# A change to a kernel

A Trainium2 kernel in raw Bass. Each change is traced through the code before it is run; then its result is given, and at the end why.

## The inputs

From the reference program:

~~~python
D_MODEL = 1024
BATCH = 1
SEQ = 256
DEPTH = 2
HEAD_DIM = 64
DIFF_W = (D_MODEL * 3 // 8)
DELTA_W = (D_MODEL * 3 // 8)
CONV_CH = D_MODEL - DIFF_W - DELTA_W
DIFF_HEADS = DIFF_W // HEAD_DIM
DIFF_DIM = HEAD_DIM // 2
DELTA_HEADS = DELTA_W // HEAD_DIM
CONV_WIDTH = 31
SHORT_CONV = 3
CHUNK = 64
Q_BLOCK = 128
D_FF = 4 * D_MODEL
IN_W = 2 * CONV_CH + 3 * DIFF_W + 4 * DELTA_W + 4 * DELTA_HEADS
NORM_EPS = 1e-6
GRID_W = 64
CTX_LEN = 256
N_MIXERS = 2
N_MLA_LAYERS = (DEPTH + N_MIXERS - 1) // N_MIXERS
N_POOL_LAYERS = DEPTH // N_MIXERS
MLA_HEADS = 8
QK_NOPE_DIM = 128
QK_ROPE_DIM = 64
V_HEAD_DIM = 128
Q_LORA_RANK = 384
KV_LORA_RANK = 256
MLA_IN_DIM = Q_LORA_RANK + KV_LORA_RANK + QK_ROPE_DIM
ROPE_THETA = 10000.0
POOL_WINDOWS = (2, 4, 8, 16)
N_POOL_GROUPS = 4
POOL_GROUP_DIM = D_MODEL // N_POOL_GROUPS
PEER_HEADS = 8
PEER_N_KEYS = 128
PEER_N_EXPERTS = PEER_N_KEYS * PEER_N_KEYS
PEER_QUERY_DIM = 256
PEER_HALF = PEER_QUERY_DIM // 2
PEER_TOPK = 16
def setup_inputs(seed=0):
    out = dict(first_inputs(seed))
    for name, value in second_inputs(seed + 1).items():
        if name != "x":
            out[name + "_2"] = value
    return out
def setup_inputs(seed=0):
    import zlib
    import numpy as np
    out = dict(_drawn_inputs(seed))
    spreads = {}
    factors = {'conv_ln_b': 4.242,
     'ctx_2': 8.0,
     'c_ctx_2': 6.676,
     'b_mod_2': 3.368,
     'mla_w_in_2': 2.962,
     'mla_q_norm_2': 8.0,
     'mla_kv_norm_2': 8.0,
     'mla_w_uq_2': 5.65,
     'mla_w_ukv_2': 2.893,
     'mla_w_o_2': 2.788,
     'pool_scale_2': 5.185}
    for name, (base, spread) in spreads.items():
        noise = np.random.default_rng([zlib.crc32(name.encode()), seed]).standard_normal(out[name].shape)
        drawn = base * np.exp(spread * noise) if base else spread * noise
        out[name] = jnp.asarray(drawn.astype(out[name].dtype))
    for name, factor in factors.items():
        out[name] = (out[name] * factor).astype(out[name].dtype)
    return out
~~~

## The kernel

This version passes the check below. Parts that the changes do not touch are left out, as marked.

~~~python
from contextlib import ExitStack
import math
import numpy as np
import concourse.bass as bass
from concourse import mybir
F32 = mybir.dt.float32
F32R = mybir.dt.float32r
U32 = mybir.dt.uint32
BF16 = mybir.dt.bfloat16
ALU = mybir.AluOpType
ACT = mybir.ActivationFunctionType
AX = mybir.AxisListType
P = 128
S = 256
TB = S // P
D = 1024
KT = D // P
# ... lines 18 to 29 left out
RING = 4
SLOT = 2048
# ... lines 32 to 58 left out
class Stream:
    def __init__(self):
        self.base, self.before, self.prior = {}, {}, {}
# ... lines 62 to 83 left out
    def ring(self, seg, pos):
        return (pos + (seg[:5] == "early") + FF_RING * (seg == "ff")) % RING
    def loaded(self, seg, pos, lay=None):
        r = self.ring(seg, pos)
        n = 16 * (self.before[seg][r] + pos // RING + 1)
        return n if lay is None else lay * (16 * self.per_layer[r]) + n
# ... lines 90 to 92 left out
STREAM = Stream()
# ... lines 94 to 106 left out
        self.filled = ctx.enter_context(nc.semaphore(f"{name}_bank_filled"))
# ... lines 108 to 112 left out
    def give(self, pe, key, it=None):
        i = self.at[key]
        assert i == self.next["pe"] % self.n, (key, i, self.next["pe"])
        self.next["pe"] += 1
        if i >= NBANK:
            w = self.who[i - NBANK]
            pe.wait_ge(self.read[w], self._at(it, self.total[w], self.nth[i - NBANK]))
        return i % NBANK
# ... lines 121 to 126 left out
    def evac(self, eng, key, it=None):
        i = self.at[key]
        w = self.who[i]
        eng.wait_ge(self.read[w], self._at(it, self.total[w], self.nth[i]))
# ... lines 131 to 171 left out
        self.sem, self.per, self.name = ctx.enter_context(nc.semaphore(name)), per, name
# ... lines 173 to 177 left out
    def __init__(self, eng, sem, per, it=None):
        self.eng, self.sem, self.per, self.it, self.n = eng, sem, per, it, 0
# ... lines 180 to 274 left out
def plan_memory(nc, ctx, k):
    start = -(-nc.sbuf_base // 32) * 32
    ring = ctx.enter_context(nc.sbuf_tensor("ring", [P, RING * SLOT], F32))
# ... lines 278 to 281 left out
    k.ring = [ring[:, i * SLOT:(i + 1) * SLOT] for i in range(RING)]
    ring_r = k.alias("ring_r", -RING * SLOT, RING * SLOT)
    k.ring_r = [ring_r[:, i * SLOT:(i + 1) * SLOT] for i in range(RING)]
    k.x = a.take(TB, D)
    k.hT_r = shaped(k.alias("hT_r", a.off, KT * S)[:, :], KT, S)
    k.hT = a.take(KT, S)
    k.stat = a.take(16)
    k.zero = a.take(64).bitcast(BF16)
    k.zero_row = a.take(256).bitcast(BF16)
# ... lines 291 to 372 left out
class Release:
# ... lines 374 to 377 left out
    def pay(self, ins):
        if self.owed:
            ins.then_inc(self.k.weights_used, self.owed)
            self.owed = 0
def slot(k, pe, seg, pos, lay=None):
    r = STREAM.ring(seg, pos)
    pe.wait_ge(k.weights_loaded[r], STREAM.loaded(seg, pos, lay))
    return k.ring[r]
def pe_transpose_x(k, pe, J, key, lay, n, rel=None):
# ... lines 387 to 400 left out
def pe_clear(k, pe, rel=None):
# ... lines 402 to 407 left out
def dve_mix_low(k, v, lay, i):
    r = STREAM.ring("mix", 2 + i)
    v.wait_ge(k.w_high_ready, mix_split(lay, i))
    v.tensor_tensor(k.ring_r[r], k.ring[r], k.mix_high[i].bitcast(F32), ALU.subtract).then_inc(k.w_low_ready, 1)
def act_mix_high(k, a, lay, i):
    r = STREAM.ring("mix", 2 + i)
    a.wait_ge(k.weights_loaded[r], STREAM.loaded("mix", 2 + i, lay))
    a.activation(k.mix_high[i], k.ring[r], ACT.Copy).then_inc(k.w_high_ready, 1)
def pe_layer(k, pe, lay):
    J, c, ps, rel = k.J1, k.c, k.psum, Release(k)
# ... lines 418 to 424 left out
        for kt in range(KT):
# ... lines 426 to 433 left out
    def project(i, key):
        if i in SPLIT_MIX:
            pe.wait_ge(k.w_low_ready, mix_split(lay, i))
# ... lines 437 to 440 left out
        for half in range(1 if key == ("s", 4) else 2):
            for kt in range(KT):
                to, cols = ps[b][:, half * S:(half + 1) * S], slice(half * 1024 + kt * P, half * 1024 + (kt + 1) * P)
# ... lines 444 to 518 left out
        for kt in range(part * KT // 2, (part + 1) * KT // 2):
# ... lines 520 to 629 left out
    def out_kt(kt, tbs=range(TB)):
# ... lines 631 to 704 left out
        for kt in range(KT):
# ... lines 706 to 709 left out
        for kt in range(KT):
# ... lines 711 to 728 left out
        for kk in range(2 if i == 0 else 1):
# ... lines 730 to 734 left out
    ps = k.psum
# ... lines 736 to 738 left out
        for kt in range(KT):
# ... lines 740 to 788 left out
        for kk in range(2):
# ... lines 790 to 820 left out
def dve_halves(k, v, X):
    def u_low(u, j):
        v.wait_ge(X.u_high, j)
        v.tensor_tensor(X.ring_r[u][:, 0:D], X.ring[u][:, 0:D], X.uh[u % 2].bitcast(F32), ALU.subtract).then_inc(X.u_split, 1)
    def v_low(u, j):
        v.wait_ge(X.v_high, j)
        v.tensor_tensor(X.ring_r[u][:, D:SLOT], X.ring[u][:, D:SLOT], X.vh[u % 2].bitcast(F32), ALU.subtract).then_inc(X.v_split, 1)
    return u_low, v_low
def dve_experts(k, v, seg, n, X, lay, factor, static=False, squared=False, aside=None):
    base, chain0 = X.base(lay), lay * 2 * n
    u_low, v_low = dve_halves(k, v, X)
    def weight(i, u, j, count):
        if squared:
            v.wait_ge(X.squared, j)
            v.tensor_tensor(X.gl[u % 2], X.g[u % 2], X.gh[u % 2].bitcast(F32), ALU.subtract).then_inc(X.weighted, 1)
# ... lines 836 to 841 left out
        v.tensor_tensor(X.gl[u % 2], X.g[u % 2], X.gh[u % 2].bitcast(F32), ALU.subtract).then_inc(X.weighted, 1)
# ... lines 843 to 865 left out
def late_down(k, eng, l, t):
    if t < 2:
        eng.wait_ge(k.weights_used, STREAM.used(f"exp{l}", EXP_SLOTS - 2 + t))
    elif t % 2:
        eng.wait_ge(k.weights_used, STREAM.used(f"late{l}", (t - 2) // 2))
    else:
        eng.wait_ge(k.late_down, l * HALF_SLOTS + (t - 2) // 2 + 1)
def dve_late(k, v, X, l):
    for t in range(EARLY):
# ... lines 875 to 881 left out
        v.tensor_tensor(k.ring_r[r][:, w], k.ring[r][:, w], X.late_vh[t % 4].bitcast(F32), ALU.subtract).then_inc(k.late_split, 1)
        v.wait_ge(k.late_g_high, j)
        v.tensor_tensor(X.gl[t % 2], g, X.gh[t % 2].bitcast(F32), ALU.subtract).then_inc(k.late_weighted, 1)
def act_late(k, a, X, l):
    def v_high(t):
        r, half = t // 2 % RING, t % 2
        if half == 0:
            a.wait_ge(k.weights_loaded[r], STREAM.loaded(f"late{l}", t // 2))
# ... lines 890 to 893 left out
        a.activation(X.late_vh[t % 4], k.ring[r][:, half * D:(half + 1) * D], ACT.Copy).then_inc(k.late_v_high, 1)
    v_high(0)
    v_high(1)
    for t in range(EARLY):
        late_down(k, a, l, t)
        a.wait_ge(k.late_g, l * EARLY + t + 1)
        a.activation(X.gh[t % 2], X.late_g[t % 2], ACT.Copy).then_inc(k.late_g_high, 1)
        if t + 2 < EARLY:
            v_high(t + 2)
def dve_layer(k, v, sd, lay):
    J, c, ps = k.J1, k.c, k.psum
# ... lines 905 to 916 left out
    v.wait_ge(k.w_high_ready, lay * MIX_SPLITS + 1)
    v.tensor_tensor(k.mix_h[1], k.hT, k.mix_h[0].bitcast(F32), ALU.subtract).then_inc(k.w_low_ready, 1)
# ... lines 919 to 943 left out
    v.tensor_tensor(k.ekd[:, :, :], k.gsum_c[:, :, 12:24], k.gsum_c[:, :, 0:12], ALU.subtract).then_inc(k.gc_ready.sem, 1)
# ... lines 945 to 954 left out
    def decays(gs):
        for g in gs:
# ... lines 957 to 959 left out
            v.tensor_tensor(E, shaped(ps[b][:, 0:BLOCKS], GH, CHUNK), bc(k.gsum_c[:, tb, dr * GH:dr * GH + GH].unsqueeze(2), GH, CHUNK),
                            ALU.subtract).then_inc(J.read["dve"], 1)
# ... lines 962 to 1011 left out
    def score(m_):
        b = J.take(v, "dve", ("sc", m_), lay)
        v.scalar_tensor_tensor(k.prob[:, m_, :, :], k.dist[:, :, :], slopes[m_ // 2], shaped(ps[b][:, :], TB, S),
                               ALU.mult, ALU.subtract).then_inc(J.read["dve"], 1)
# ... lines 1016 to 1048 left out
    for name, to, E in (("kk", k.A, k.EB), ("qk", k.AQT, k.AQT)):
# ... lines 1050 to 1063 left out
    v.tensor_tensor(k.TT[:, :, :], mask("eye", MATS), k.DT[:, :, :], ALU.subtract).then_inc(k.P0_ready.sem, 1)
# ... lines 1065 to 1081 left out
    for lv in range(len(LEVELS)):
# ... lines 1083 to 1087 left out
        for g in range(GRP):
            if lv < last:
                accumulate(("ty", lv, g), k.T, g, ALU.subtract)
            accumulate(("tyt", lv, g), k.TT, g, ALU.subtract)
# ... lines 1092 to 1100 left out
    for n in range(4):
# ... lines 1102 to 1104 left out
        if n:
            J.evac(v, ("ao", n - 1), lay)
            b = J.take(v, "dve", ("qs", n), lay)
            for dr, (tb, par) in enumerate(where):
                rows = slice(par * 64, par * 64 + 64)
# ... lines 1110 to 1112 left out
        if n < 3:
            for dr, (tb, par) in enumerate(where):
                b = J.take(v, "dve", ("kv", n, dr), lay)
                for p in range(PAIRS):
                    for hp in range(2):
                        rows = slice(hp * 64, hp * 64 + 64)
# ... lines 1119 to 1126 left out
        if n >= 2:
            for dr, (tb, par) in enumerate(where):
                rows = slice(par * 64, par * 64 + 64)
# ... lines 1130 to 1132 left out
        for dr, (tb, par) in enumerate(where):
            rows = slice(par * 64, par * 64 + 64)
# ... lines 1135 to 1145 left out
    for i in range(2):
        n = 2 if i == 0 else 1
        b = J.take(v, "dve", ("yx", i), lay)
        v.scalar_tensor_tensor(k.hT[:, 5 + 2 * i:5 + 2 * i + n, :], shaped(ps[b][:, 0:n * S], n, S), k.vec[:, V_DN:V_DN + 1],
# ... lines 1150 to 1155 left out
    for i in range(4):
        wait(k.h_high, i + 1)
        b = J.take(v, "dve", ("h2", i), lay)
        for kk in range(2):
            kt = 2 * i + kk
            m = v.scalar_tensor_tensor(k.hT_r[:, kt, :], ps[b][:, kk * S:(kk + 1) * S], k.vec[:, V_MLP + kt:V_MLP + kt + 1],
                                       k.FF.hh[:, kt, :].bitcast(F32), ALU.mult, ALU.subtract)
# ... lines 1163 to 1168 left out
    def modulation(i, u):
        if u < MOD_CHUNKS:
            v.wait_ge(k.mod_loaded[u], i * 16 + lay * (16 * KT) + 16)
            for ctx in range(2 if u == 0 and lay == 0 else 1):
                to = 0 if ctx else 1 + u
                n = u + (u > 0) + ctx if lay == 0 else u
                v.wait_ge(k.mod_added, i * per + (MOD_END[lay] - (KT - 1) * per - 2 * per + n + 1))
                v.scalar_tensor_tensor(k.mod_sum[:, to, :], k.mod_in[u], k.cs[:, bass.ds(i + 8 * ctx, 1)], k.mod_sum[:, to, :],
# ... lines 1177 to 1192 left out
def act_evac_h(k, a, J, key, col, lay):
    for i in (0, 2):
        b = J.take(a, "act", (key, i), lay)
        for kk in range(2):
            kt = 2 * i + kk
            m = a.activation(k.hT[:, kt, :], k.psum[b][:, kk * S:(kk + 1) * S], ACT.Copy, scale=k.vec[:, col + kt:col + kt + 1])
# ... lines 1199 to 1207 left out
def act_evac_mod(k, a, J, key, lay, c0, c1):
    b = J.take(a, "act", key, lay if key == "mod" else None)
    a.activation(k.mod_raw[:, lay, c0:c1], k.psum[b][:, 0:c1 - c0], ACT.Copy).then_inc(J.read["act"], 1)
def act_layer(k, a, lay):
    J, ps = k.J1, k.psum
# ... lines 1213 to 1227 left out
    a.activation(k.mix_h[0], k.hT, ACT.Copy).then_inc(k.w_high_ready, 1)
    act_mix_high(k, a, lay, 0)
    act_mix_high(k, a, lay, 1)
    def copy(key, dst, n, func=ACT.Copy, **kw):
        b = J.take(a, "act", key, lay)
        a.activation(dst, n(ps[b]) if callable(n) else ps[b][:, 0:n], func, **kw).then_inc(J.read["act"], 1)
    for tb in range(TB):
        b = J.take(a, "act", ("bd", tb), lay)
        sa.done(a.activation(k.ba[:, tb, :], ps[b][:, 0:24], ACT.Copy))
        a.activation(k.dv[:, tb, :], ps[b][:, 24:BD], ACT.Copy).then_inc(J.read["act"], 1)
# ... lines 1238 to 1268 left out
    def heads(i):
        b = J.take(a, "act", ("d", i), lay)
        for kk in range(2):
            t = 2 * i + kk
            m = a.activation(k.qkd[:, t, :], ps[b][:, kk * S:(kk + 1) * S], ACT.Copy, scale=DD ** -0.5 if t < 3 else 1.0)
# ... lines 1274 to 1290 left out
    def out_head(h):
        b = J.take(a, "act", ("av", h), lay)
        for qb in range(TB):
            m = a.activation(k.od[:, qb, h * HD:(h + 1) * HD], ps[b][:, qb * HD:(qb + 1) * HD], ACT.Copy,
# ... lines 1295 to 1313 left out
    for lv in range(len(LEVELS)):
        for g in range(GRP):
            stack(("y", lv, g), k.Y, g)
        if lv == 0:
            for i in range(2):
                n = 2 if i == 0 else 1
                copy(("yd", i), k.hT[:, 2 + 2 * i:2 + 2 * i + n, :], lambda t, n=n: shaped(t[:, 0:n * S], n, S), scale=k.sub[:, :])
# ... lines 1321 to 1327 left out
    a.activation(k.hT[:, 0:2, :], k.cxc[:, :, :], ACT.Silu).then_inc(k.conv_out.sem, 1)
# ... lines 1329 to 1341 left out
    for i in range(4):
        b = J.peek(a, ("h2", i), lay)
        for kk in range(2):
            kt = 2 * i + kk
            m = a.activation(k.FF.hh[:, kt, :], ps[b][:, kk * S:(kk + 1) * S], ACT.Copy, scale=k.vec[:, V_MLP + kt:V_MLP + kt + 1])
# ... lines 1347 to 1352 left out
def act_halves(k, a, seg, X, slay):
    def u_high(u, more, j=None):
        a.wait_ge(k.weights_loaded[STREAM.ring(seg, u)], STREAM.loaded(seg, u, slay) + more)
        if j is not None:
            a.wait_ge(X.up, j)
        a.activation(X.uh[u % 2], X.ring[u][:, 0:D], ACT.Copy).then_inc(X.u_high, 1)
    def v_high(u, used=None):
        if used is not None:
            a.wait_ge(k.weights_used, used)
        a.activation(X.vh[u % 2], X.ring[u][:, D:SLOT], ACT.Copy).then_inc(X.v_high, 1)
    return u_high, v_high
def act_experts(k, a, seg, n, X, lay, func, static=False, squared=False):
    base = X.base(lay)
    slay = None if static else lay
    first = STREAM.used(seg, 0, slay)
    u_high, v_high = act_halves(k, a, seg, X, slay)
    def tile(i, u, last=False):
# ... lines 1370 to 1372 left out
        if squared:
# ... lines 1374 to 1376 left out
            a.activation(X.gh[u % 2], X.g[u % 2], ACT.Copy).then_inc(X.squared, 1)
# ... lines 1378 to 1391 left out
def pool_layer(k, p, lay):
    J, c = k.J1, k.c
    sp = Steps(p, k.pool_step, POOL_STEPS, lay)
    wait = lambda sig, n=None: p.wait_ge(sig.sem, sig.at(n, lay))
    def rstd(first, second, to, sig):
        sp.link(p.tensor_scalar(to, first, second, k.eps6, ALU.add, ALU.add))
        p.tensor_tensor(to, to, k.minus_half, ALU.pow).then_inc(sig.sem, 1)
# ... lines 1399 to 1435 left out
def sp_layers(k, sp):
    w = k.dram["w1"]
    def load(r, g):
        sp.dma_start(k.ring[r], w[bass.ds(g, 1)].rearrange("a p n -> (a p) n")).then_inc(k.weights_loaded[r], 16)
    def used(pos, lay, seg="mix"):
        sp.wait_ge(k.weights_used, STREAM.used(seg, pos, lay))
# ... lines 1442 to 1446 left out
    for lay in range(DEPTH):
# ... lines 1448 to 1451 left out
        for j in range(RING):
            used(STREAM.prior[("ff", 0, j)], lay)
            load(STREAM.ring("ff", j), base + (MIX_SLOTS + j))
# ... lines 1455 to 1458 left out
        with sp.Fori(0, FF_SLOTS // 4 - 1) as i:
            for u in range(4):
                sp.wait_ge(k.weights_used, STREAM.used("ff", u, lay) + i * 4)
                load(STREAM.ring("ff", u), base + i * 4 + (MIX_SLOTS + 4 + u))
# ... lines 1463 to 1466 left out
        for n in range(FF_SLOTS - RING, FF_SLOTS):
            used(n, lay, "ff")
            load(STREAM.ring("ff", n), base + (LAYER_SLOTS + STREAM.ring("ff", n)))
# ... lines 1470 to 1485 left out
FULL_ROWS, PART_COLS = 4, 4
FULL = FULL_ROWS * TOPK
CANDS = FULL + (TOPK - FULL_ROWS) * PART_COLS
SPLIT_QUERIES = range(1, 7)
LOW_BEFORE = {1: (4, 5), 2: (6,)}
SPLIT_MIX = (0, 1, 2, 3, 9)
# ... lines 1492 to 1497 stand in the diff
    return "act" if i % 2 == 0 else "dve"
def mla_jobs():
    j = [("mod1", "act")] + [(("ct", i), both(i)) for i in range(4)] + [(("xt", i), both(i)) for i in range(4)]
    j += [(("zq", i), "act") for i in range(3)] + [(("zk", 0), "act"), ("sq", "act"), (("zk", 1), "act"), ("zr", "act")]
    j += [("sk", "act"), ("rk", "dve")]
    j += [(("uq", i), "act") for i in range(6)]
    j += [(("rq", i), "dve") for i in range(2)]
    j += [(("uk", i), both(i)) for i in range(MH)]
    j += [(("uv", i), both(i)) for i in range(8)]
# ... lines 1507 to 1513 left out
def peer_jobs():
    j = [(("xt", i), both(i)) for i in range(4)]
    j += [(("q", 0), "act")]
    for h in range(1, PH):
        j += [(("q", h), "act"), (("s", h - 1), "act")]
    j += [(("eu", 0), "act"), (("s", PH - 1), "act")]
    j += [(("eu", t), "act") for t in range(1, EARLY_SELECT - 1)]
    j += [(("rt", i), "act") for i in range(2)] + [(("eu", EARLY_SELECT - 1), "act")]
    j += [(("g", i), "act") for i in range(2)]
    return j
# ... lines 1524 to 1531 stand in the diff
    k.hot = [shaped(b.take(1024), 2, 4, P)]
    k.rT = b.take(3, S)
    b.take(SPLIT - (b.off - k.late))
    k.vec2 = b.take(YCOLS)
    k.mod = b.take(2, 48)
# ... lines 1537 to 1571 left out
    k.gbc, k.lng, k.lnb, k.diag = n.take(D), n.take(D), n.take(D), n.take(8, P)
    k.ptmp = [k.diag.rearrange("p a b -> p (a b)")[:, i * 512:(i + 1) * 512] for i in range(2)]
# ... lines 1574 to 1585 left out
    k.gsum = r.take(TB, PH // 2)
    k.sel = r.take(TB, 3, PH, TOPK)
    k.early = r.take(EARLY_SELECT, S)
    k.early2 = [k.sb[:, k.late + KT * S + i * S:k.late + KT * S + (i + 1) * S] for i in range(3)]
    k.early2.append(k.sb[:, k.exp_at + 3 * S:k.exp_at + 4 * S])
    high = lambda name, at, n: k.alias(name, at, n)[:, :]
# ... lines 1592 to 1597 stand in the diff
    k.zp = q.take(KT, LZ)
    k.za = [q.take(2, LZ) for _ in range(2)]
    k.pooled = q.take(KT, S)
    k.LZ = LZ
    k.inv_count = q.take(len(WINDOWS), S)
def pe_transpose(k, pe, J, key, src, it=None, ready=None, at=None, warm=False):
# ... lines 1604 to 1615 left out
def pe_row(k, pe, J, sig, it=None):
    pe.wait_ge(k.diag_ready.sem, sig)
    for i in range(2):
        b = J.give(pe, (("g", i)), it)
        pe.matmul(k.psum[b][:, :], k.c["ones"], k.diag[:, 4 * i:4 * i + 4, :], start=True, stop=True).then_inc(J.filled, 1)
def pe_out(k, pe, seg, pos0, src):
    for s in range(4):
        w = slot(k, pe, seg, pos0 + s)
# ... lines 1624 to 1632 left out
    pe.matmul(k.psum[0][:, 0:64], k.zero[:, :], k.zero_row[:, 0:64], start=True, stop=True).then_inc(k.y2_acc.sem, 1)
def pe_three(pe, out, left, right, start, stop):
    parts = ((left[0], right[0]), (left[0], right[1]), (left[1], right[0]))
    for i, (l, r) in enumerate(parts):
        m = pe.matmul(out, l, r, start=start and i == 0, stop=stop and i == 2)
    return m
def pe_out_three(k, pe, seg, pos0, src, w_high, done):
    for s in range(4):
        w = k.ring_r[STREAM.ring(seg, pos0 + s)]
        pe.wait_ge(k.w_low_ready, MLA_FIRST + done + s + 1)
        for tb in range(TB):
            for kk in range(2):
                kt = 2 * s + kk
                for half in range(2):
                    cols = slice(kk * D + half * 512, kk * D + (half + 1) * 512)
                    m = pe_three(pe, k.psum[4 + 2 * tb + half][:, :], [t[:, tb * P:(tb + 1) * P] for t in src(kt)],
# ... lines 1649 to 1652 left out
    pe.matmul(k.psum[0][:, 0:64], k.zero[:, :], k.zero_row[:, 0:64], start=True, stop=True).then_inc(k.y2_acc.sem, 1)
def pe_mla(k, pe):
    J, c, ps = k.J2, k.c, k.psum
# ... lines 1656 to 1658 left out
    pe_transpose(k, pe, J, "xt", k.x, None, k.x_done, lambda tb: k.x_done.at(2 * tb + 2, DEPTH - 1))
    J.evac(pe, ("xt", 2))
    J.evac(pe, ("xt", 3))
    rel = Release(k)
    for t, key in enumerate([("zq", 0), ("zq", 1), ("zq", 2), ("zk", 0), ("zk", 1), "zr"]):
        if t == 4:
            pe.wait_ge(k.z_squares, 1)
            b = J.give(pe, "sq")
            for i in range(3):
                m = pe.matmul(ps[b][:, 0:S], c["ones"], k.zsq[:, i, :], start=i == 0, stop=i == 2)
                rel.pay(m) if i == 0 else None
            m.then_inc(J.filled, 1)
        w = slot(k, pe, "mla", t // 2)
        n = S if t < 3 else TOK
        b = J.give(pe, key)
        for kt in range(KT):
            m = pe.matmul(ps[b][:, 0:n], w[:, (t % 2) * D + kt * P:(t % 2) * D + (kt + 1) * P], k.hc[:, kt, 0:n],
                          start=kt == 0, stop=kt == KT - 1)
            if kt == 0:
                rel.pay(m)
# ... lines 1679 to 1683 left out
    for i in range(2):
        m = pe.matmul(ps[b][:, :], c["ones"], k.zksq[:, i, :], start=i == 0, stop=i == 1)
        rel.pay(m) if i == 0 else None
# ... lines 1687 to 1691 left out
    for i in range(6):
        b = J.give(pe, ("uq", i))
        for kk in range(2):
            t = 2 * i + kk
            w = slot(k, pe, "mla", 3 + t // 5)
            if t % 5 == 0 and t:
                rel.owe()
            for kt in range(3):
                m = pe.matmul(ps[b][:, kk * S:(kk + 1) * S], w[:, (t % 5) * 384 + kt * P:(t % 5) * 384 + (kt + 1) * P],
                              k.zq[:, kt, :], start=kt == 0, stop=kt == 2)
                if kt == 0:
                    rel.pay(m)
# ... lines 1704 to 1706 left out
    for i in range(2):
        b = J.give(pe, ("rq", i))
        for kk in range(2):
            m = pe.matmul(ps[b][:, kk * S:(kk + 1) * S], c["rot"], k.qr[:, 2 * i + kk, :], start=True, stop=True)
            rel.pay(m)
        m.then_inc(J.filled, 1)
    pe.wait_ge(k.w_low_ready, MLA_FIRST + 2)
    hi, lo = k.mla_high[6], k.ring_r[STREAM.ring("mla", 6)]
    for h in range(MH):
        b = J.give(pe, ("uk", h))
        for kt in range(2):
            cols = slice(h * 256 + kt * P, h * 256 + (kt + 1) * P)
            m = pe_three(pe, ps[b][:, :], (hi[:, cols], lo[:, cols]), (k.kv_high[:, kt, :], k.kv_low[:, kt, :]), kt == 0, kt == 1)
        m.then_inc(J.filled, 1)
    rel.owe()
    pe.wait_ge(k.w_low_ready, MLA_FIRST + 3)
    hi, lo = k.mla_high[7], k.ring_r[STREAM.ring("mla", 7)]
    for i in range(8):
        tok, half = slice(i // 2 * P, (i // 2 + 1) * P), i % 2
        b = J.give(pe, ("uv", i))
        for kt in range(2):
            cols = slice(kt * D + half * 512, kt * D + (half + 1) * 512)
            m = pe_three(pe, ps[b][:, :], (k.kv_high[:, kt, tok], k.kv_low[:, kt, tok]), (hi[:, cols], lo[:, cols]), kt == 0, kt == 1)
            rel.pay(m) if kt == 0 else None
# ... lines 1731 to 1735 left out
    def score_pair(n):
        for i in (n, n + 1):
# ... lines 1738 to 1741 left out
            rel.pay(m)
        for i in (n, n + 1):
            h, qb = unit(i)
            rows = slice((h % 2) * ROPE, (h % 2 + 1) * ROPE)
# ... lines 1746 to 1769 left out
    pe_row(k, pe, J, 1)
# ... lines 1771 to 1774 left out
def pe_peer(k, pe, l):
    J, c, ps = k.J3, k.c, k.psum
    if l:
        pe_warm(k, pe, (k.J4.at[("g", 1)] + 1) % NBANK, WARM_BLOCK[0])
    pe_transpose(k, pe, J, "xt", k.x, l, k.x2_done, lambda tb: k.x2_done.at(4 * l + tb + 1), warm=l == 1)
    J.evac(pe, ("xt", 2), l)
    J.evac(pe, ("xt", 3), l)
    rel = Release(k)
    def query(h):
        r = STREAM.ring(f"qk{l}", h)
        if h in SPLIT_QUERIES:
            pe.wait_ge(k.w_low_ready, query_split(l, h) + l + 1)
        else:
            pe.wait_ge(k.weights_loaded[r], STREAM.loaded(f"qk{l}", h))
        b = J.give(pe, ("q", h), l)
        for kk in range(2):
            for kt in range(KT):
                to, w = ps[b][:, kk * S:(kk + 1) * S], slice(kk * D + kt * P, kk * D + (kt + 1) * P)
                if h in SPLIT_QUERIES:
                    m = pe_three(pe, to, (k.q_high[query_high(h)][:, w], k.ring_r[r][:, w]), (k.PX.hh[:, kt, :], k.h_low[:, kt, :]),
                                 kt == 0, kt == KT - 1)
                else:
                    m = pe.matmul(to, k.ring[r][:, w], k.hT[:, kt, :], start=kt == 0, stop=kt == KT - 1)
                rel.pay(m) if kt == 0 else None
        m.then_inc(J.filled, 1)
        rel.owe()
    def score(h):
        J.evac(pe, ("q", h), l)
        b = J.give(pe, ("s", h), l)
        for tb in range(TB):
            for a in range(2):
                hh = 2 * h + a
                m = pe.matmul(ps[b][:, (2 * tb + a) * P:(2 * tb + a + 1) * P], k.qT[:, hh, tb * P:(tb + 1) * P],
                              k.keys[:, hh * P:(hh + 1) * P], start=True, stop=True)
                rel.pay(m)
        m.then_inc(J.filled, 1)
    def early_up(t):
        w = slot(k, pe, f"early{l}", t // 2)
        b = J.give(pe, ("eu", t), l)
        for kt in range(KT):
            m = pe.matmul(ps[b][:, 0:S], w[:, (t % 2) * D + kt * P:(t % 2) * D + (kt + 1) * P], k.hT[:, kt, :],
                          start=kt == 0, stop=kt == KT - 1)
            rel.pay(m) if kt == 0 else None
# ... lines 1818 to 1829 left out
    for i, (arr, n) in enumerate(((0, 2), (2, 1))):
# ... lines 1831 to 1833 left out
        for a in range(n):
            for tb in range(TB):
                m = pe.transpose(ps[b][:, a * S + tb * P:a * S + (tb + 1) * P],
                                 k.sel[:, tb, arr + a, :, :].rearrange("p h k -> p (h k)"), c["ident"])
                rel.pay(m)
# ... lines 1839 to 1842 left out
    for g in range(W_GROUPS):
# ... lines 1844 to 1853 left out
        if part == 0:
            w = slot(k, pe, f"early{l}", t // 2)
            if e >= 4:
                pe.wait_ge(k.up_read, l * EARLY_BUILD + e - 3)
        for kt in (2 * part, 2 * part + 1):
            m = pe.matmul(ps[b][:, 0:S], w[:, (t % 2) * D + kt * P:(t % 2) * D + (kt + 1) * P], k.hT[:, kt, :],
                          start=kt == 0, stop=kt == KT - 1)
            rel.pay(m) if kt == 0 else None
# ... lines 1862 to 1865 left out
    def first_up():
        X = k.PX
# ... lines 1868 to 1870 left out
        hi, lo = (lambda kt: X.uh[0][:, kt * P:(kt + 1) * P]), (lambda kt: X.ring_r[0][:, kt * P:(kt + 1) * P])
        for kt in range(KT):
            for w in (hi, lo):
                m = pe.matmul(ps[0][:, 0:S], w(kt), X.hh[:, kt, :], start=(kt, w) == (0, hi), stop=False)
                rel.pay(m)
        for kt in range(KT):
# ... lines 1877 to 1883 left out
    pe_experts(k, pe, EXP_SLOTS, k.PX, l, k.y_exp, first_up, l, lambda: pe_row(k, pe, J, 2 * l + 2, l))
def pe_pool(k, pe):
    J, ps = k.J4, k.psum
    pe_warm(k, pe, (k.J3.at[("g", 1)] + 1) % NBANK, WARM_BLOCK[0])
    pe_transpose(k, pe, J, "xt", k.x, None, k.x2_done, lambda tb: k.x2_done.at(2 + tb + 1), warm=True)
    J.evac(pe, ("xt", 2))
# ... lines 1890 to 1906 stand in the diff
            for kt in range(2):
                o = (g * 4 + dt * 2 + kt) * P
                m = pe.matmul(ps[b][:, dt * S:(dt + 1) * S], w[:, o:o + P], k.pooled[:, 2 * g + kt, :], start=kt == 0, stop=kt == 1)
# ... lines 1910 to 1923 stand in the diff
    for i in range(4):
        if J.who[J.at[(key, i)]] != who:
            continue
        b = J.take(eng, who, (key, i), it)
        for kk in range(2):
            kt = 2 * i + kk
# ... lines 1930 to 1935 left out
def dve_diag(k, v, col, n):
    v.tensor_tensor(k.diag[:, :, :], bc(k.c["ident"].unsqueeze(1), KT, P), bc(col.unsqueeze(2), KT, P), ALU.mult)\
     .then_inc(k.diag_ready.sem, 1)
def dve_post_norm(k, v, sd, J, n, acc, at, it=None):
    J.evac(v, ("g", 1), it)
    def normalise(tb):
        v.wait_ge(k.ln_rstd.sem, k.ln_rstd.at(2 * n + tb + 1))
        v.tensor_scalar(k.x[:, tb, :], k.x[:, tb, :], k.mv[:, tb, 0:1], k.stat[:, 12 + tb:13 + tb], ALU.subtract, ALU.mult)\
# ... lines 1944 to 1956 left out
    if n == 3:
        v.wait_ge(k.ln_loaded, 32 * (n + 1))
        v.wait_ge(k.ln_var.sem, k.ln_var.at(2 * n + 2))
        for tb in range(TB):
            sd.done(v.scalar_tensor_tensor(k.x[:, tb, :], k.x[:, tb, :], k.mv[:, tb, 0:1], k.lng, ALU.subtract, ALU.mult))
# ... lines 1962 to 1969 left out
def dve_affine_scale(k, v, sd, J, n, it=None):
    J.peek(v, ("xt", 3), it)
    v.wait_ge(k.ln_loaded, 32 * (n + 1))
    for tb in range(TB):
        sd.done(v.tensor_tensor(k.x[:, tb, :], k.x[:, tb, :], k.lng, ALU.mult))
def dve_affine_shift(k, v, sd):
    sd.settle()
    for tb in range(TB):
        sd.done(v.tensor_tensor(k.x[:, tb, :], k.x[:, tb, :], k.lnb, ALU.add))
    sd.settle()
# ... lines 1980 to 2004 left out
def dve_mla(k, v, sd):
    J, ps = k.J2, k.psum
    mod_evac(k, v, J, "dve", "ct", lambda kt: k.hc[:, kt, S:TOK], k.mod_raw[:, 0, 48:56], k.mod_raw[:, 0, 56:64])
    mod_evac(k, v, J, "dve", "xt", lambda kt: k.hc[:, kt, 0:S], k.mod_raw[:, 0, SH1:SH1 + 8], k.mod_raw[:, 0, SC1:SC1 + 8])
# ... lines 2009 to 2027 left out
    w_low(k, v, "mla", 6, k.mla_high, 1)
    v.wait_ge(k.w_high_ready, MLA_FIRST + 2)
    v.tensor_tensor(k.kv_low[:, :, :], k.zkv[:, :, :], k.kv_high.bitcast(F32), ALU.subtract).then_inc(k.w_low_ready, 1)
    w_low(k, v, "mla", 7, k.mla_high, 3)
# ... lines 2032 to 2048 left out
    def take_o(h):
        b = J.take(v, "dve", ("o", h))
        sd.link(v.tensor_copy(k.o_high[h], ps[b][:, 0:S]))
        v.tensor_tensor(k.hT_r[:, h, :], ps[b][:, 0:S], k.o_high[h].bitcast(F32), ALU.subtract).then_inc(J.read["dve"], 1)
    maximum(0)
    maximum(1)
    for n in range(2 * MH):
# ... lines 2056 to 2062 left out
        if n in LOW_BESIDE:
            w_low(k, v, "mla", LOW_BESIDE[n], k.mla_high, LOW_BESIDE[n] - 4)
    w_low(k, v, "mla", 10, k.mla_high, 6)
    take_o(MH - 2)
    take_o(MH - 1)
    w_low(k, v, "mla", 11, k.mla_high, 7)
    dve_post_norm(k, v, sd, J, 0, k.y2_acc, 0)
def w_low(k, v, seg, pos, high, n):
    r = STREAM.ring(seg, pos)
    v.wait_ge(k.w_high_ready, MLA_FIRST + n)
    v.tensor_tensor(k.ring_r[r], k.ring[r], high[pos].bitcast(F32), ALU.subtract).then_inc(k.w_low_ready, 1)
def act_w_high(k, a, seg, pos, high):
    r = STREAM.ring(seg, pos)
    a.wait_ge(k.weights_loaded[r], STREAM.loaded(seg, pos))
    a.activation(high[pos], k.ring[r], ACT.Copy).then_inc(k.w_high_ready, 1)
# ... lines 2078 to 2084 stand in the diff
    v.tensor_tensor(k.ring_r[r], k.ring[r], k.q_high[query_high(i)].bitcast(F32), ALU.subtract).then_inc(k.w_low_ready, 1)
def act_query_high(k, a, l, i):
    r = STREAM.ring(f"qk{l}", i)
    a.wait_ge(k.weights_loaded[r], STREAM.loaded(f"qk{l}", i))
    if i - 4 in SPLIT_QUERIES:
        k.J3.peek(a, ("q", i - 4), l)
    a.activation(k.q_high[query_high(i)], k.ring[r], ACT.Copy).then_inc(k.w_high_ready, 1)
# ... lines 2092 to 2105 left out
def dve_select(k, v, sd, h0, h1):
    both = [(tb, hh) for tb in range(TB) for hh in range(2 * h0, 2 * h1)]
    dve_top16(k, v, sd, [(k.s[:, tb, hh, :], k.s2[:, tb, hh - 2 * h0, :], k.val[:, tb, hh, :], k.ix[:, tb, hh, :]) for tb, hh in both])
    sd.done(v.tensor_copy(k.ixf[:, :, 2 * h0:2 * h1, :], k.ix[:, :, 2 * h0:2 * h1, :]))
    for tb in range(TB):
        val = k.val[:, tb, :, :].rearrange("p (h a) k -> p h a k", a=2)[:, h0:h1, :, :]
        cand = k.cand[:, tb, 0:h1 - h0, :]
        for at, rows, n in ((0, slice(0, FULL_ROWS), TOPK), (FULL, slice(FULL_ROWS, TOPK), PART_COLS)):
# ... lines 2114 to 2118 left out
    both = [(tb, h) for tb in range(TB) for h in range(h0, h1)]
    dve_top16(k, v, sd, [(k.cand[:, tb, h - h0, :], k.cand2[:, tb, h - h0, :], k.top[:, tb, h, :], k.pos[:, tb, h, :]) for tb, h in both])
def dve_gates(k, v, sd, l, part):
    n = PH // 2
    hs = slice(part * n, part * n + n)
    top = k.top[:, :, hs, :]
    v.tensor_tensor(k.sel[:, :, 2, hs, :], top, bc(top[:, :, :, 0:1], TB, n, TOPK), ALU.subtract).then_inc(k.gate2_arg.sem, 1)
# ... lines 2126 to 2133 left out
    sd.link(v.scalar_tensor_tensor(posa, part_[:, :, :, :], FULL / PART_COLS - FULL_ROWS, full[:, :, :, :], ALU.subtract, ALU.max))
    sd.done(v.scalar_tensor_tensor(full[:, :, :, :], posa, -float(TOPK), c[:, :, :, :], ALU.mult, ALU.add))
    sd.link(v.scalar_tensor_tensor(part_[:, :, :, :], posa, -float(PART_COLS), c[:, :, :, :], ALU.mult, ALU.add))
    sd.link(v.scalar_tensor_tensor(posb, part_[:, :, :, :], float(FULL - FULL_ROWS * PART_COLS), full[:, :, :, :], ALU.subtract, ALU.max))
# ... lines 2138 to 2155 left out
def dve_peer(k, v, sd, l):
    J = k.J3
    mod_evac(k, v, J, "dve", "xt", lambda kt: k.hT[:, kt, :], k.hshift[:, 2 * l, :], k.hscale[:, 2 * l, :], l)
    dve_affine_scale(k, v, sd, J, 2 * l, l)
    J.evac(v, ("xt", 2), l)
    v.wait_ge(k.hh_ready, l + 1)
    v.tensor_tensor(k.h_low, k.hT, k.PX.hh.bitcast(F32), ALU.subtract).then_inc(k.w_low_ready, 1)
    dve_query_low(k, v, l, 1)
    dve_query_low(k, v, l, 2)
    dve_affine_shift(k, v, sd)
# ... lines 2166 to 2195 left out
    X, first = k.PX, k.PX.base(l)
# ... lines 2197 to 2200 left out
    for half in range(2):
        kts = slice(half * KT // 2, (half + 1) * KT // 2)
        v.tensor_tensor(k.hT_r[:, kts, :], k.hT[:, kts, :], X.hh[:, kts, :].bitcast(F32), ALU.subtract).then_inc(X.h_split, 1)
# ... lines 2204 to 2211 left out
    dve_late(k, v, k.PX, l)
    v.wait_ge(k.late_weighted, (l + 1) * EARLY)
    dve_diag(k, v, k.mod[:, l, G2:G2 + 8], 2 * l + 2)
    dve_post_norm(k, v, sd, J, 2 * l + 1, k.y_exp, 2 * l, l)
def dve_pool(k, v, sd):
    J = k.J4
    L = k.LZ
    v.memset(k.zp[:, :, 0:8], 0.0).then_inc(k.zp_cleared, 1)
# ... lines 2220 to 2227 stand in the diff
        while step < w:
            n -= step
            dst = k.za[flip]
            sd.link(v.tensor_tensor(dst[:, :, 0:n], src[:, :, 0:n], src[:, :, step:step + n], ALU.add))
            src, step, flip = dst, step * 2, 1 - flip
        first = 8 - w // 2
        if g == 0:
            v.wait_ge(k.counts_loaded, 16)
# ... lines 2236 to 2241 stand in the diff
            m = v.tensor_scalar(k.hT[:, 2 * g + dt, :], k.psum[b][:, dt * S:(dt + 1) * S],
                                k.vec2[:, Y_PS + 2 * g + dt:Y_PS + 2 * g + dt + 1], None, ALU.mult)
        m.then_inc(J.read["dve"], 1)
    dve_post_norm(k, v, sd, J, 2, k.y2_acc, 2)
def act_gate_row(k, a, J, n, it=None):
    for i in range(2):
        a.dma_start((k.lng, k.lnb)[i], k.dram["ln"][n:n + 1, i * D:(i + 1) * D].to_broadcast([P, D])).then_inc(k.ln_loaded, 16)
    for i in range(2):
        b = J.take(a, "act", ("g", i), it)
        a.activation(k.gbc[:, i * 512:(i + 1) * 512], k.psum[b][:, :], ACT.Copy).then_inc(J.read["act"], 1)
def act_keys(k, a, l):
    a.dma_start(k.keys, k.dram["w2"][KEY_SLOTS[l]]).then_inc(k.keys_loaded, 16)
def act_mla(k, a, sa):
    J, ps = k.J2, k.psum
# ... lines 2256 to 2259 left out
    mod_evac(k, a, J, "act", "xt", lambda kt: k.hc[:, kt, 0:S], k.mod_raw[:, 0, SH1:SH1 + 8], k.mod_raw[:, 0, SC1:SC1 + 8])
    def copy(key, dst, n, **kw):
        b = J.take(a, "act", key)
        a.activation(dst, n(ps[b]) if callable(n) else ps[b][:, 0:n], kw.pop("func", ACT.Copy), **kw).then_inc(J.read["act"], 1)
# ... lines 2264 to 2274 left out
    for i in range(6):
        dst = k.qn[:, 2 * i:2 * i + 2, :] if i < 4 else k.qr[:, 2 * i - 8:2 * i - 6, :]
        copy(("uq", i), dst, lambda t: shaped(t[:, :], 2, S))
        if i == 1:
            act_w_high(k, a, "mla", 6, k.mla_high)
            a.wait_ge(k.ckv_ready, 1)
            a.activation(k.kv_high[:, :, :], k.zkv[:, :, :], ACT.Copy).then_inc(k.w_high_ready, 1)
            act_w_high(k, a, "mla", 7, k.mla_high)
# ... lines 2283 to 2294 left out
    for n in range(2 * MH):
# ... lines 2296 to 2301 left out
        if n in HIGH_BESIDE:
            act_w_high(k, a, "mla", HIGH_BESIDE[n], k.mla_high)
    act_w_high(k, a, "mla", 11, k.mla_high)
# ... lines 2305 to 2308 left out
def act_peer(k, a, sa, l):
    J = k.J3
    a.wait_ge(k.x2_done.sem, k.x2_done.at(4 * l + 2))
    a.wait_ge(k.h_columns, 1)
    mod_evac(k, a, J, "act", "xt", lambda kt: k.hT[:, kt, :], k.hshift[:, 2 * l, :], k.hscale[:, 2 * l, :], l)
    def query(h):
        b = J.take(a, "act", ("q", h), l)
        a.activation(k.qT[:, 2 * h:2 * h + 2, :], shaped(k.psum[b][:, :], 2, S), ACT.Copy).then_inc(J.read["act"], 1)
    def score(h):
        b = J.take(a, "act", ("s", h), l)
        a.activation(k.s[:, :, 2 * h:2 * h + 2, :], shaped(k.psum[b][:, :], TB, 2, NK), ACT.Copy).then_inc(J.read["act"], 1)
    def gates(part):
        hs = slice(part * PH // 2, (part + 1) * PH // 2)
# ... lines 2322 to 2330 left out
    J.evac(a, ("xt", 2), l)
    J.evac(a, ("xt", 3), l)
    a.activation(k.PX.hh, k.hT, ACT.Copy).then_inc(k.hh_ready, 1)
# ... lines 2334 to 2336 left out
    for h in range(1, PH):
        query(h)
        score(h - 1)
        if h + 3 in SPLIT_QUERIES:
# ... lines 2341 to 2348 left out
    for i, (arr, n) in enumerate(((0, 2), (2, 1))):
        b = J.take(a, "act", ("rt", i), l)
        a.activation(k.rT[:, arr:arr + n, :], shaped(k.psum[b][:, 0:n * S], n, S), ACT.Copy).then_inc(J.read["act"], 1)
    early_up(EARLY_SELECT - 1)
    base, X = l * W_GROUPS, k.PX
    u_high, v_high = act_halves(k, a, f"exp{l}", X, None)
    for g in range(W_GROUPS):
# ... lines 2356 to 2358 left out
        a.activation(k.W[:, 4 * g:4 * g + 4, :], shaped(k.psum[g % 4][:, :], 4, P), ACT.Copy).then_inc(k.w_read, 1)
# ... lines 2360 to 2376 left out
    act_late(k, a, k.PX, l)
    a.wait_ge(k.late_weighted, (l + 1) * EARLY)
    act_gate_row(k, a, J, 2 * l + 1, l)
def act_pool(k, a, sa):
    J = k.J4
    a.wait_ge(k.x2_done.sem, k.x2_done.at(4))
    a.wait_ge(k.h_columns, 2)
    act_keys(k, a, 1)
# ... lines 2385 to 2390 stand in the diff
    for g in (0, 2):
        b = J.take(a, "act", ("gp", g))
        for dt in range(2):
            m = a.activation(k.hT[:, 2 * g + dt, :], k.psum[b][:, dt * S:(dt + 1) * S], ACT.Copy,
                             scale=k.vec2[:, Y_PS + 2 * g + dt:Y_PS + 2 * g + dt + 1])
        m.then_inc(J.read["act"], 1)
# ... lines 2397 to 2405 left out
def sp_second(k, sp, upto=9):
    def load(r, src):
        sp.dma_start(k.ring[r], src).then_inc(k.weights_loaded[r], 16)
    def used(g):
        sp.wait_ge(k.weights_used, g + 1)
    def read_back(l, s):
        early_written(k, sp, l)
        sp.dma_start(k.PX.back[s % RING], k.spill[s // 2:s // 2 + 1].rearrange("a p n -> (a p) n")[:, s % 2 * 512:s % 2 * 512 + 512])\
# ... lines 2414 to 2421 left out
    for seg, n, src in segments[:{2: 1, 3: 5, 4: 6}.get(upto, 10)]:
        for pos in range(0 if seg == "mla" else RING):
            used(STREAM.prior[(seg, 0, pos)])
            load(STREAM.ring(seg, pos), src[pos])
# ... lines 2426 to 2428 left out
        if n == EXP_SLOTS:
            with sp.Fori(1, n // 4) as i:
                for u in range(4):
                    sp.wait_ge(k.weights_used, i * 4 + (STREAM.used(seg, u) - 4))
                    load(u, src[bass.ds(i * 4 + u, 1)].rearrange("a p n -> (a p) n"))
        else:
            for pos in range(RING, n):
                used(STREAM.base[seg] + pos - RING)
                load(STREAM.ring(seg, pos), src[pos])
                if seg[:4] == "late":
                    read_back(int(seg[4]), pos)
class Pass:
    def __init__(self, k, ctx, nc, name, n, at, hi, shift=0):
# ... lines 2442 to 2449 left out
        self.hh = shaped(high[:, 0:KT * S], KT, S)
# ... lines 2451 to 2453 left out
        self.ring, self.ring_r = ([t[(u + shift) % RING] for u in range(RING)] for t in (k.ring, k.ring_r))
# ... lines 2455 to 2458 left out
def build(nc, dram, out, upto=9):
    with ExitStack() as ctx:
# ... lines 2461 to 2464 left out
        sem = lambda n: ctx.enter_context(nc.semaphore(n))
# ... lines 2466 to 2514 left out
        k.diag_ready = sig("diag_ready", 4)
# ... lines 2516 to 2541 left out
        k.w_high_ready, k.w_low_ready = sem("w_high_ready"), sem("w_low_ready")
# ... lines 2543 to 2569 left out
        k.weights_loaded = [sem(f"weights_loaded{r}") for r in range(RING)]
# ... lines 2571 to 2574 left out
        k.PX = Pass(k, ctx, nc, "peer_pass", EXP_SLOTS, k.exp_at, k.late)
# ... lines 2576 to 2609 left out
        def _(v):
            v.memset(k.zero[:, :], 0.0).then_inc(k.zeroed, 1)
            v.memset(k.zero_row[:, :], 0.0).then_inc(k.zeroed, 1)
# ... lines 2613 to 2647 left out
    kk, m = w.shape
# ... lines 2649 to 2666 left out
    kk, n = w.shape
# ... lines 2668 to 2743 left out
~~~

## The check

Each version is built for the chip and then run in the instruction-level simulator with its race detector on. The run must end, and the outputs must be finite and agree with the reference within bounds. A version can fail by a data race, a semaphore race, a deadlock, NaN or inf, wrong values, a read of memory that it has not written, or a refusal by the build. The simulator fills memory that was never written with NaN and refuses most reads of bytes that still belong to an earlier tile.

## Change 1, to the kernel above

~~~diff
--- before.py
+++ after.py
@@ -1492,6 +1492,7 @@
 MIX_SPLITS = len(SPLIT_MIX) + 1
 MLA_FIRST = DEPTH * MIX_SPLITS
 MLA_SPLITS = MLA_FIRST + 7
+POOL_SPLITS = 4
 def unit(n):
     return 2 * (n // 4) + n % 2, n // 2 % 2
 def both(i):
@@ -1524,8 +1525,7 @@
 def pool_jobs():
     j = [(("xt", i), both(i)) for i in range(4)]
     j += [(("z", i), "act") for i in range(4)]
-    j += [(("gp", i), both(i)) for i in range(4)]
-    j += [(("g", i), "act") for i in range(2)]
+    j += [(("gp", i), both(i)) for i in range(3)] + [(("g", i), "act") for i in range(2)] + [(("gp", 3), "dve")]
     return j
 def plan_memory2(k):
     b = Arena(k.sb, k.free)
@@ -1592,6 +1592,7 @@
     k.h_low = shaped(high("h_low", n.off, KT * S), KT, S)
     k.q_high = [high(f"q_high{i}", at, SLOT)
                 for i, at in enumerate((k.late + KT * S, k.late + KT * S + SLOT, n.off + KT * S, n.off + KT * S + SLOT))]
+    k.pool_high = {1: k.q_high[0], 2: k.q_high[1], 3: k.q_high[2]}
     assert n.off + KT * S + 2 * SLOT <= k.block1_end - DEPTH * MOD_COLS
     q = Arena(k.sb, work)
     LZ = S + 24
@@ -1890,17 +1891,26 @@
     J.evac(pe, ("xt", 3))
     rel = Release(k)
     for i in range(4):
-        w = slot(k, pe, "pool", i)
+        if i:
+            pe.wait_ge(k.w_low_ready, POOL_LOW + i + 1)
+        else:
+            pe.wait_ge(k.weights_loaded[0], STREAM.loaded("pool", 0))
         b = J.give(pe, ("z", i))
         for kk in range(2):
             for kt in range(KT):
-                m = pe.matmul(ps[b][:, kk * S:(kk + 1) * S], w[:, kk * D + kt * P:kk * D + (kt + 1) * P], k.hT[:, kt, :],
-                              start=kt == 0, stop=kt == KT - 1)
+                to, w = ps[b][:, kk * S:(kk + 1) * S], slice(kk * D + kt * P, kk * D + (kt + 1) * P)
+                if i:
+                    m = pe_three(pe, to, (k.pool_high[i][:, w], k.ring_r[i][:, w]), (k.PX.hh[:, kt, :], k.h_low[:, kt, :]),
+                                 kt == 0, kt == KT - 1)
+                else:
+                    m = pe.matmul(to, k.ring[0][:, w], k.hT[:, kt, :], start=kt == 0, stop=kt == KT - 1)
                 rel.pay(m) if kt == 0 else None
         m.then_inc(J.filled, 1)
         rel.owe()
     w = slot(k, pe, "pool", 4)
     for g in range(4):
+        if g == 3:
+            pe_row(k, pe, J, 3)
         pe.wait_ge(k.pooled_ready, g + 1)
         b = J.give(pe, ("gp", g))
         for dt in range(2):
@@ -1910,14 +1920,8 @@
                 rel.pay(m)
         m.then_inc(J.filled, 1)
     rel.owe()
-    pe.wait_ge(k.diag_ready.sem, 3)
     J.evac(pe, ("gp", 2))
     J.evac(pe, ("gp", 3))
-    for i in range(2):
-        b = J.give(pe, ("g", i))
-        m = pe.matmul(ps[b][:, 0:64], k.zero[:, :], k.zero_row[:, 0:64], start=True, stop=True)
-        rel.pay(m)
-        pe.matmul(ps[b][:, :], k.c["ones"], k.diag[:, 4 * i:4 * i + 4, :], start=True, stop=True).then_inc(J.filled, 1)
     J.evac(pe, ("g", 1))
     pe_out(k, pe, "pool", 5, k.hT)
 def mod_evac(k, eng, J, who, key, dst, shift, scale, it=None):
@@ -2078,7 +2082,9 @@
 def query_high(i):
     return i % 4
 def query_split(l, i):
-    return MLA_SPLITS + l * len(SPLIT_QUERIES) + i - SPLIT_QUERIES[0] + 1
+    return MLA_SPLITS + l * (len(SPLIT_QUERIES) + POOL_SPLITS) + i - SPLIT_QUERIES[0] + 1
+POOL_HIGH = MLA_SPLITS + len(SPLIT_QUERIES)
+POOL_LOW = POOL_HIGH + 1
 def dve_query_low(k, v, l, i):
     r = STREAM.ring(f"qk{l}", i)
     v.wait_ge(k.w_high_ready, query_split(l, i))
@@ -2220,8 +2226,11 @@
     v.memset(k.zp[:, :, 8 + S:L], 0.0).then_inc(k.zp_cleared, 1)
     mod_evac(k, v, J, "dve", "xt", lambda kt: k.hT[:, kt, :], k.hshift[:, 1, :], k.hscale[:, 1, :])
     dve_diag(k, v, k.mod[:, 1, G1:G1 + 8], 3)
-    dve_affine_scale(k, v, sd, J, 1)
-    dve_affine_shift(k, v, sd)
+    J.evac(v, ("xt", 2))
+    v.wait_ge(k.w_high_ready, POOL_HIGH + 1)
+    v.tensor_tensor(k.h_low, k.hT, k.PX.hh.bitcast(F32), ALU.subtract).then_inc(k.w_low_ready, 1)
+    for i in (1, 2):
+        w_low(k, v, "pool", i, k.pool_high, POOL_HIGH - MLA_FIRST + i + 1)
     for g, w in enumerate(WINDOWS):
         J.evac(v, ("z", g))
         src, n, step, flip = k.zp[:, 2 * g:2 * g + 2, :], L, 1, 0
@@ -2236,6 +2245,11 @@
         sd.link(v.tensor_tensor(k.pooled[:, 2 * g:2 * g + 2, :], src[:, :, first:first + S], bc(k.inv_count[:, g:g + 1, :], 2, S), ALU.mult))
         v.tensor_tensor(k.pooled[:, 2 * g:2 * g + 2, :], k.pooled[:, 2 * g:2 * g + 2, :], k.zp[:, 2 * g:2 * g + 2, 8:8 + S],
                         ALU.subtract).then_inc(k.pooled_ready, 1)
+        if g == 0:
+            w_low(k, v, "pool", 3, k.pool_high, POOL_HIGH - MLA_FIRST + 4)
+        if g == 1:
+            dve_affine_scale(k, v, sd, J, 1)
+            dve_affine_shift(k, v, sd)
     for g in (1, 3):
         b = J.take(v, "dve", ("gp", g))
         for dt in range(2):
@@ -2385,6 +2399,11 @@
     a.dma_start(k.inv_count[:, :, :], k.dram["const"][:, C_POOL:CONST].rearrange("p (w s) -> p w s", s=S)).then_inc(k.counts_loaded, 16)
     mod_evac(k, a, J, "act", "xt", lambda kt: k.hT[:, kt, :], k.hshift[:, 1, :], k.hscale[:, 1, :])
     a.wait_ge(k.zp_cleared, 2)
+    J.evac(a, ("xt", 2))
+    J.evac(a, ("xt", 3))
+    a.activation(k.PX.hh, k.hT, ACT.Copy).then_inc(k.w_high_ready, 1)
+    for i in (1, 2, 3):
+        act_w_high(k, a, "pool", i, k.pool_high)
     for i in range(4):
         b = J.take(a, "act", ("z", i))
         a.activation(k.zp[:, 2 * i:2 * i + 2, 8:8 + S], shaped(k.psum[b][:, :], 2, S), ACT.Copy).then_inc(J.read["act"], 1)
~~~

### Trace

1. Hunks in order.
 - `POOL_SPLITS = 4` is added.
 - `pool_jobs` puts `g` 0 and 1 before `("gp", 3)`.
 - `k.pool_high` aliases `q_high[0..2]` for pool positions 1 to 3.
 - `pe_pool`: z1 to z3 become three-part products on `ring_r[i]`, `pool_high[i]`, `PX.hh`, `h_low`. `pe_row(k, pe, J, 3)` moves ahead of gp3. The `g` loop, with a zero matmul, `rel.pay(m)` and the diag wait, goes.
 - `query_split` steps by 10 per layer; `POOL_HIGH` and `POOL_LOW` appear.
 - `dve_pool` adds `h_low` and three `w_low` calls, and moves the affine pair after g == 1.
 - `act_pool` adds two evac waits, the `hh` copy and three `act_w_high` calls.

2. Bank order. Jobs are xt 0-3, z 4-7, gp0-2 at 8-10 (banks 0-2), g0 and g1 at 11 and 12 (banks 3, 0), gp3 at 13 (bank 1). PE gives follow that order: gp0, gp1, gp2, then `pe_row` gives g0 and g1, then gp3. ACT takes z0-3, gp0, gp2, g0, g1; DVE takes gp1, gp3. `give` at 11 waits for z3's read, at 12 for gp0's, at 13 for gp1's. `pe_out` accumulates in banks 4-7. No job is in those: bank 0 (g1) is closed by `J.evac(pe, ("g", 1))`, bank 1 (gp3) by `J.evac(pe, ("gp", 3))`, and bank 2 (gp2) by the evac of gp2.

3. Diag wait. The removed `pe.wait_ge(k.diag_ready.sem, 3)` is replaced inside `pe_row` by `pe.wait_ge(k.diag_ready.sem, sig)` with sig = 3. `dve_diag(..., 3)` is traced early on DVE, before the group loop, so nothing in gp3 stands ahead of it.

4. High counts. Call M = `MLA_SPLITS`. Layer 0 queries 1 to 6 bring `w_high_ready` to M+6 = `POOL_HIGH`. The pool's `hh` gives M+7, and positions 1, 2, 3 give M+8, M+9, M+10. DVE waits `POOL_HIGH + 1` = M+7 for h_low, and `w_low` waits `MLA_FIRST + POOL_HIGH - MLA_FIRST + i + 1`: M+8 for i = 1, M+9 for i = 2, M+10 for position 3. Layer 1's query 1 becomes M+10+1 = M+11. All agree.

5. Low counts. Layer 0 adds h_low and six splits: M+7 = `POOL_LOW`. Pool h_low gives M+8, positions 1-3 M+9 to M+11. PE waits `POOL_LOW + i + 1`: M+9, M+10, M+11. Layer 1: h_low M+12, query 1 M+13; PE waits `query_split(1, 1) + 1 + 1` = M+13. Agreed. The printed increments of each counter come from one engine.

6. Does every new operand have a writer first? ACT copies `hT` to `PX.hh` after `J.evac` of xt2 and xt3, which orders both engines' evacuations. DVE reads `hh` and `hT` after M+7; its own xt3 write is ordered through ACT's wait. PE reads `h_low`, `pool_high[i]` and `ring_r[i]` after the low count. `STREAM.ring("pool", i)` is i % 4, so `ring_r[i]` for i = 1..3 and `ring[0]` are the right slots. Operand types match those of `query`. Whether `q_high[0..2]` overlaps zp, za, pooled or inv_count depends on `work`, whose definition is left out; no overlap is visible.

7. Could the moved affine race with `act_gate_row`'s DMA into `lng` and `lnb`, which DVE now reads later? The printed helper writes them before taking g. Its call stands in lines left out after the gp loop; if it follows ACT's take of gp2, that take needs PE's gp2, which waits `pooled_ready` 3. DVE increments that for g = 2 only after `dve_affine_shift`, whose last line is `sd.settle()`. That order protects the reads. The write of `k.x` is held behind the PE transpose by `J.peek(v, ("xt", 3), it)`.

8. Cycle inside the splits? ACT does hh and positions 1, 2, 3 before any z. DVE does positions 1 and 2, then waits for z0's read, then position 3. PE z0 needs only `weights_loaded[0]` and hT; z1 and z2 need positions 1 and 2; z3 needs position 3, which follows group 0. Each chain advances.

9. Releases. `Release.pay` is `ins.then_inc(self.k.weights_used, self.owed)`, so a debt reaches the semaphore only through a later `pay`. By hand in `pe_pool`, with B the global index of pool position 0: z0 owes, z1's first three-part product pays (count B+1); z1's debt is paid in z2 (B+2); z2's in z3 (B+3); z3's by a gp0 matmul (B+4). After the four gp groups comes `rel.owe()` for position 4. In the old code the zero matmul of g0 followed with `rel.pay(m)`, giving B+5.

10. Who pays position 4 now? After `rel.owe()` stand `J.evac` of gp2, gp3 and g1, and `pe_out(k, pe, "pool", 5, k.hT)`. `pe_row(k, pe, J, 3)` takes no `rel` and its only increment is on `J.filled`; besides, it runs before the debt arises. `pe_out` takes no `rel` either, so this local object is out of its reach. `pe_peer` builds a new `rel = Release(k)`. The debt is never paid. The body of `pe_out` is partly left out, but its own releases are the same as in the passing code, where B+5 was reached without it.

11. Effect at once: SP loads positions 4 to 8 through `used(STREAM.base[seg] + pos - RING)`, and `used(g)` waits `weights_used >= g + 1`. Position 8 goes into ring slot 0 and needs B+5. If `pe_out` releases position 5 before it needs position 8, that increment makes B+5 and the load goes out; otherwise SP and PE stop here already.

12. Effect at the latest: at the end of the pool the nine slots have given at most B+8 instead of B+9. For segment `qk1`, position 0 sits in ring slot 0, whose previous holder is pool position 8, so SP waits `weights_used >= B+9`. PE's next release can come only after `query(0)` in `pe_peer(k, pe, 1)`, which first waits `pe.wait_ge(k.weights_loaded[r], ...)` with r = 0, on the very load SP has not issued. SP waits for PE and PE waits for SP. The warm and transpose work before it carries no printed release.

13. Weighing. The split counts and affine move hold on the printed lines. The lost payment is independent of schedule: with the zero matmul gone, `weights_used` stays one short for good, and the run is expected to stop no later than the first weight load of the second expert layer. Neither a wrong value nor a race is expected before it. Forecast: a hang.

Verdict before the run: it deadlocks (chance of passing: 4 in 100).

### Result

The version deadlocked.

~~~text
DeadlockException: Deadlock detected!
simulate(): machine quiescent with 22 timeline(s) still parked — deadlock:
  core 0 I-13433: parked on SemWait { wait: SyncWait { sync_type: semaphore, id: 179, ant_name: Some("w_high_ready"), wait_mode: sem_ge_imm, wait_value: Some(30), wait_reg: None }, receive_overhead_ns: 7 }
  core 0 I-16200: parked on SemWait { wait: SyncWait { sync_type: semaphore, id: 218, ant_name: Some("weights_loaded1"), wait_mode: sem_ge_imm, wait_value: Some(1072), wait_reg: None }, receive_overhead_ns: 8 }
[cut]
~~~

## Trying a fix

Steps 10 and 12 found it: the pool's position 4 debt is never paid. The cut message agrees: `w_high_ready` 30 is layer 1's query 1 (19 + 10 + 1), and `weights_loaded1` 1072 is likely its load, behind SP's stalled position 0. A payment must follow gp3.

~~~diff
--- before.py
+++ after.py
@@ -1923,4 +1923,5 @@
     J.evac(pe, ("gp", 2))
     J.evac(pe, ("gp", 3))
+    rel.pay(pe.matmul(ps[b][:, 0:64], k.zero[:, :], k.zero_row[:, 0:64], start=True, stop=True))
     J.evac(pe, ("g", 1))
     pe_out(k, pe, "pool", 5, k.hT)
~~~

The zero matmul comes after every gp matmul on position 4 and carries the missing increment, so `weights_used` reaches the counts SP waits for. Its target is bank 1, which `J.evac(pe, ("gp", 3))` has closed. The evacuations need none of the held loads. The remaining risk is a fault in layer 1, such as an aliased buffer or a split count, that the deadlock hid; this seems small. Chance of passing: 90 in 100.

The patched version passed the check.

The run confirms that one payment after gp3 is enough for this check; it was not run on a chip. The patch cures the fault and keeps the whole change. It adds one zero matmul, and the payment waits for the evacuations of gp2 and gp3, as the old one did. The printed loop shows that `b` is gp3's bank. That this is bank 1 rests on left-out lines. Handing `rel` to `pe_out` would be another place.

## Why change 1 failed

The deciding rule comes from the code: `Release.pay` puts the increment on the instruction it is given, so a debt needs a later `pay` of the same `Release`. The body of `rel.owe()` is left out; that it only records the debt is read from its name and its use, and the patched run agrees. Before the change, the zero matmul in the `g` loop did so for position 4. A chip would hang too (not run): the Trainium skill's "Debugging Trainium Hangs" names unsatisfiable semaphore waits as a usual cause of a kernel-level hang.

The trace in hindsight. The forecast of a hang was right. Steps 9 and 10 decided it and hold. Step 12 placed the stop at the `qk1` loads, which the message supports, and step 4's count of M+11 holds with M = 19.

Step 2's banks rest on `NBANK` being four, which is not printed. Steps 6 and 7 lean on left-out lines and say so. Step 12's previous holder rests on the unprinted `STREAM.prior`. The failing run settles step 11's doubt: it reached layer 1's queries, so position 8's load did not stop it. The patched version leaves the split counts of steps 4 and 5 as they were, and it passed, so no second fault showed.

To carry over. When a block is removed or moved in a kernel that defers semaphore releases to a later instruction, list every deferred debt and check that a paying instruction still follows each one.
